# A change to a kernel

A Trainium2 kernel in Tile. Each change is traced through the code before it is run; then its result is given, and at the end why.

## The inputs

From the reference program:

~~~python
D_MODEL = 1024
BATCH = 1
SEQ = 256
DEPTH = 2
GRID_W = 64
CTX_LEN = 256
HEAD_DIM = 64
BRANCH_WIDTH = 512
N_BRANCH = 3
SGU_GROUPS = 4
SGU_GROUP_DIM = BRANCH_WIDTH // SGU_GROUPS
SGU_CHUNK = 128
SWA_Q_HEADS = BRANCH_WIDTH // HEAD_DIM
SWA_KV_HEADS = 2
SWA_GROUP = SWA_Q_HEADS // SWA_KV_HEADS
SWA_WINDOW = 128
SWA_BLOCK = 128
ROPE_BASE = 10000.0
GLA_HEADS = 4
GLA_DK = 64
GLA_DV = BRANCH_WIDTH // GLA_HEADS
GLA_RANK = 16
GLA_NORMALIZER = 16.0
GLA_CHUNK = 64
FFN_DIM = 4 * D_MODEL
EPS = 1e-6
IN_SPLITS = (
    BRANCH_WIDTH, BRANCH_WIDTH,
    SWA_Q_HEADS * HEAD_DIM, SWA_KV_HEADS * HEAD_DIM, SWA_KV_HEADS * HEAD_DIM,
    GLA_HEADS * GLA_DK, GLA_HEADS * GLA_DK, BRANCH_WIDTH, BRANCH_WIDTH,
    GLA_RANK, GLA_RANK,
    N_BRANCH * D_MODEL,
)
IN_DIM = sum(IN_SPLITS)
kernel_name = 'hybrid_gated_dit_block'
_first_inputs = setup_inputs
_narrow_inputs = setup_inputs
~~~

The reference program's inputs, by name, type and shape:

~~~text
x: float32 [1, 256, 1024]
c: float32 [1, 1024]
ctx: float32 [1, 256, 1024]
c_ctx: float32 [1024]
w_ada: float32 [2, 1024, 6144]
b_ada: float32 [2, 6144]
w_in: float32 [2, 1024, 6432]
q_norm: float32 [2, 64]
k_norm: float32 [2, 64]
sink: float32 [2, 8]
sgu_norm: float32 [2, 512]
w_sgu: float32 [2, 4, 128, 128]
b_sgu: float32 [2, 4, 128]
w_gate_f: float32 [2, 16, 256]
b_gate_f: float32 [2, 256]
w_gate_b: float32 [2, 16, 256]
b_gate_b: float32 [2, 256]
gla_norm: float32 [2, 128]
w_br: float32 [2, 3, 512, 1024]
w_o: float32 [2, 1024, 1024]
w_ff1: float32 [2, 1024, 4096]
w_ff2: float32 [2, 4096, 1024]
~~~

## The kernel

This version passes the check below. Parts that the changes do not touch are left out, as marked.

~~~python
import numpy as np
import concourse.bacc as bacc
import concourse.bass as bass
import concourse.tile as tile
from concourse import mybir
from concourse.bass_utils import run_bass_kernel_spmd
from concourse.masks import make_identity
F32 = mybir.dt.float32
F32R = mybir.dt.float32r
BF16 = mybir.dt.bfloat16
U8 = mybir.dt.uint8
AF = mybir.ActivationFunctionType
ALU = mybir.AluOpType
AX = mybir.AxisListType
P = 128
D = 1024
KT = D // P
SEQ = 256
DEPTH = 2
HD = 64
NH = 8
NKV = 2
BW = 512
FF = 4096
GRID_W = 64
EPS = 1e-6
CONST_GELU = float(np.sqrt(2.0 / np.pi))
C_U, C_VA, C_QB, C_KB, C_QC, C_KC, C_VC, C_RC, C_Z, C_G = (
    0, 512, 1024, 1536, 1792, 2048, 2304, 2816, 3328, 3360)
SPLIT_AHEAD = 2
# ... lines 31 to 33 left out
    def bgroup(mat, c0, n):
        for kk in range(0, KT, 2):
            out.append(("B", mat, c0, n, kk))
    def agroup(mat, r0, ns):
        for n in ns:
            out.append(("A", mat, r0, n * P))
# ... lines 40 to 49 left out
    def branch(b):
        for n in range(KT):
            out.append(("A", "w_in", 0, C_G + b * D + n * P))
            if n % 2 == 1:
                out.append(("R", b, n // 2))
# ... lines 55 to 69 left out
FFN_ORDER = [(1, 0, range(8)),
# ... lines 71 to 73 left out
LAT_FIRST = 4
ADA_START = ((0, 1024), (512, 1536))
BR_ORDER = [(1, 0), (1, 0)]
V_ORDER = [(C_VC, C_VA), (C_VA, C_VC)]
START_ORDER = [("B", "w_ada", c0, 512, kk) for cs in ADA_START for kk in range(0, KT, 2) for c0 in cs]
# ... lines 79 to 81 left out
START_ORDER += [("B", "w_in", C_QB, 512, kk) for kk in range(0, KT, 2)]
START_RAW = range(1, 28, 2)
def chunk_cols(spec):
    return 2 * spec[3] if spec[0] == "B" else 1024
def pack_weights(w):
    parts = []
    for l in range(DEPTH):
        win = w["w_in"][l]
        mats = {"w_in": win, "w_ada": w["w_ada"][l], "w_o": w["w_o"][l],
                "w_ff1": w["w_ff1"][l], "w_ff2": w["w_ff2"][l],
                "w_kvz": np.concatenate([win[:, C_KB:C_KB + 256], win[:, C_Z:C_Z + 32]], 1)}
        for s in layer_chunks(l):
            if s[0] == "B":
                _, m, c0, n, kk = s
                a = mats[m][kk * P:(kk + 2) * P, c0:c0 + n].reshape(2, P, n).transpose(1, 0, 2)
            elif s[0] == "A":
                _, m, r0, c0 = s
                a = mats[m][r0:r0 + D, c0:c0 + P].reshape(KT, P, P).transpose(1, 0, 2)
            else:
                _, b, n2 = s
                a = w["w_br"][l][b][:, n2 * 256:(n2 + 1) * 256].reshape(4, P, 2, P).transpose(1, 2, 0, 3)
            parts.append(np.ascontiguousarray(a).reshape(-1))
    return np.concatenate(parts)
def ada_tasks(l):
    if l == 0:
        return [(0, n, (0, 1)) for n in range(16, 48)]
    return [(1, n, (0, 1) if n < 16 else (0,)) for n in range(48)]
def shape_constants():
    t = np.arange(SEQ)
    nf = HD // 4
    freqs = (10000.0 ** (-np.arange(nf, dtype=np.float32) / nf)).astype(np.float32)
    cos = np.zeros((SEQ, HD), np.float32)
    sin = np.zeros((SEQ, HD), np.float32)
    for half, pos in ((0, t // GRID_W), (1, t % GRID_W)):
        ang = pos.astype(np.float32)[:, None] * freqs[None, :]
        c, s = np.cos(ang), np.sin(ang)
        o = half * 32
        cos[:, o:o + nf] = c
        cos[:, o + nf:o + 2 * nf] = c
        sin[:, o:o + nf] = s
        sin[:, o + nf:o + 2 * nf] = -s
    rope = np.stack([cos, sin], 0).reshape(2, 2, P, HD).transpose(2, 0, 1, 3)
    i = np.arange(P)[:, None]
    j = np.arange(P)[None, :]
    m0 = np.where(j <= i, 0.0, -1e30)
    m1 = np.where(j >= i, 0.0, -1e30)
    m, ll = i, j
    same = (m // 64) == (ll // 64)
    mi = m % 64
    li = ll % 64
    tri = np.zeros((6, P, P), np.float32)
    tri[TRI_D1F] = same * ((mi <= li) * 1.0 - (mi <= 32) * 1.0)
    tri[TRI_D1B] = same * ((mi >= li) * 1.0 - (mi >= 31) * 1.0)
    tri[TRI_LF] = same * (mi <= li)
    tri[TRI_LB] = same * (mi >= li)
    tri[TRI_D2F] = same * (mi > li)
    tri[TRI_D2B] = same * (mi < li)
    tri /= 16.0
    ind = ((i // 64) == np.arange(2)[None, :]) / 16.0
    sel = np.stack([same & (mi <= li), same & (mi >= li)], 0)
    big = np.concatenate([
        m0, m1,
        ind,
        sel.transpose(1, 0, 2).reshape(P, -1),
    ], 1).astype(np.float32)
    comb = np.zeros((34, 4), np.float32)
    for r, c in ((32, 0), (33, 1), (0, 2), (1, 3), (2, 2), (3, 3)):
        comb[r, c] = 1.0
    return {"rope": np.ascontiguousarray(rope.astype(np.float32)),
            "consts": np.ascontiguousarray(big), "comb": comb,
            "tri": np.ascontiguousarray(tri.transpose(1, 0, 2).reshape(P, -1))}
LAT = {
       "ada": 1.5, "x0": 5.0, "x1": 8.5, "half": 3.0, "kv_lat": 6.0, "kv_ctx": 4.5, "kv_out": 0.7, "q_lat": 7.5,
       "q_ctx": 5.0, "q_out": 1.0, "s_lat": 4.2, "s_ctx": 3.4, "p_lat": 2.6, "p_ctx": 2.0, "po": 1.0,
       "va0": 4.0, "va": 4.0, "u": 1.5, "mix": 1.0, "gwait": 0.0, "1gwait": 3.0, "gates": 11.0, "g1": 5.0,
       "g2": 1.5, "g3": 1.0, "g1s": 3.0, "g4": 1.8, "1g4": 7.0, "states": 8.0, "on": 4.0, "c": 1.2,
       "c_out": 1.5, "acc": 3.5, "rstd": 2.5, "rstd0": 2.0, "mod": 2.0,
       "0states": 15.2, "0s_lat": 2.83, "0mix": 1.68, "1acc": 4.66, "1s_lat": 3.91, "0g2": 1.26, "0va0": 5.01,
       "0g1s": 1.3, "1c_out": 5.35, "1on": 1.16, "1g3": 1.81, "1rstd": 2.81, "1q_lat": 12.96, "0on": 7.57,
       "1kv_out": 1.27, "0va": 5.21, "0kv_out": 0.85, "0c": 0.84, "0acc": 2.06, "0q_lat": 3.7, "1gates": 8.0,
       "0g3": 0.72, "0rstd": 1.09, "0mod": 1.91, "1g1": 4.47, "1po": 1.96, "1g1s": 2.85, "1p_lat": 2.51,
       "1g2": 1.38, "0kv_ctx": 11.97, "0u": 1.97, "0c_out": 1.17, "1mix": 1.69, "0q_out": 0.59, "0q_ctx": 3.0,
       "0p_ctx": 2.76, "0g1": 5.1, "0kv_lat": 5.88, "0p_lat": 3.64, "1states": 21.58, "1q_out": 1.38,
       "1mod": 0.72, "1va": 2.7, "1va0": 2.26, "0po": 1.02,
}
class Builder:
    def __init__(self, tc, a):
        self.tc, self.nc, self.a = tc, tc.nc, a
        self.clk = 0.0
        self.chains, self.spawned, self.flags = [], 0, set()
        self.l = 0
        self.work_held = False
        self.lo_pool = False
    def pools(self, st):
        tc = self.tc
        sb = lambda name, bufs: st.enter_context(tc.tile_pool(name=name, bufs=bufs))
        ps = lambda name, bufs: st.enter_context(
            tc.tile_pool(name=name, bufs=bufs, space=bass.MemoryType.PSUM))
        self.cp = sb("const", 1)
        self.wp = sb("weights", 3)
        self.gp = sb("big", 8)
        self.tp = sb("trans", 6)
        self.bp = sb("back", 4)
        self.sp = sb("small", 2)
        self.pmm = ps("pmm", 4)
        self.psm = ps("psm", 2)
        self.psc = ps("psc", 2)
    def big(self, shape, dt=F32, name="big"):
        return self.gp.tile(shape, dt, tag="g8", name=name)
    def work(self, shape, dt=F32, name="work"):
        return self.gp.tile(shape, dt, tag="work", bufs=1, name=name)
    def pair(self, nt, name):
        if nt == 512:
            return [self.big([P, 4, nt], F32R, name=f"{name}{p}") for p in range(2)]
        t = self.big([P, 2, 4, nt], F32R, name=name)
        return [t[:, 0], t[:, 1]]
    def halves(self, nt, name, dt=F32):
        if nt == 512:
            return [self.big([P, 4, nt], dt, name=f"{name}{i}") for i in range(2)]
        t = self.big([P, 8, nt], dt, name=name)
        return [t[:, 0:4], t[:, 4:8]]
    def tr(self, n=512, name="t"):
        return self.tp.tile([P, n], F32, tag="t2k", name=name)
    def trb(self, n=512, name="tb"):
        return self.bp.tile([P, n], F32, tag="b2k", name=name)
    def small(self, n, name):
        if name not in ("mx", "nm", "lsum"):
            return self.sp.tile([P, 8], F32, tag="r" if name[0] == "r" else "ss", bufs=3, name=name)[:, :n]
        return self.sp.tile([P, n], F32, tag="sm_" + name, name=name)
    def mm_bank(self):
        return self.pmm.tile([P, 512], F32, tag="mm", name="mm")
    def sm_bank(self):
        return self.psm.tile([P, 512], F32, tag="sm", name="sm")
    def sc_bank(self):
        return self.psc.tile([P, 512], F32, tag="sc", name="sc")
    def start_stream(self):
        self.specs = [s for l in range(DEPTH) for s in layer_chunks(l)]
        self.offs = np.concatenate([[0], np.cumsum([P * chunk_cols(s) for s in self.specs])]).tolist()
        self.split = {}
        self.emitted = 0
        self.used = 0
        self.bg = []
        self.bg_rate = 0.0
        self.bg_acc = 0.0
    def emit_chunk(self):
        nc, i = self.nc, self.emitted
        self.emitted += 1
        n = chunk_cols(self.specs[i])
        if i in START_RAW:
            raw = self.tp.tile([P, 1024], F32, tag="t4k", bufs=4, name="raw")
        else:
            raw = self.wp.tile([P, 1024], F32, tag="raw", bufs=4, name="raw")
# ... lines 234 to 238 left out
        hi = self.wp.tile([P, 1024], F32R, tag="whi", name="whi")
        lo = self.wp.tile([P, 1024], F32R, tag="wlo", name="wlo")
        nc.scalar.copy(hi[:, :n], raw[:, :n])
        eng = nc.gpsimd if self.lo_pool and i % 2 == 1 else nc.vector
        eng.tensor_tensor(lo[:, :n], raw[:, :n], hi[:, :n].bitcast(F32), op=ALU.subtract)
        self.split[i] = (hi, lo)
    def chunk(self, spec):
        i = self.used
        assert self.specs[i] == spec, (self.specs[i], spec)
        self.used += 1
        while self.emitted < min(i + 1 + SPLIT_AHEAD, len(self.specs)):
            self.emit_chunk()
        self.bg_acc += self.bg_rate
        while self.bg_acc >= 1.0 and self.bg:
            self.bg.pop(0)()
            self.bg_acc -= 1.0
        return self.split.pop(i)
    def mm(self, out, lhsT, rhs, start, stop):
        self.clk += np.prod(rhs.shape[1:]) * (2 if rhs.dtype == F32 else 1) / 2400.0
        self.nc.tensor.matmul(out, lhsT, rhs, start=start, stop=stop)
    def transpose(self, out, src):
        self.clk += 2 * src.shape[0] / 2400.0
        self.nc.tensor.transpose(out, src, self.ident)
    def spawn(self, gen, lat=0.0):
        self.chains.append([self.clk + lat, self.spawned, gen])
        self.spawned += 1
    def run(self, main):
        idle = 0
        while main is not None or self.chains:
            due = min(self.chains) if self.chains else None
            if due is None or due[0] > self.clk:
                if main is not None:
                    try:
                        if next(main) is not False:
                            idle = 0
                            continue
# ... lines 275 to 286 left out
    def lat(self, name):
        return LAT.get(f"{self.l}{name}", LAT.get(name))
    def until(self, *flags):
        while not all(f in self.flags for f in flags):
            yield 0.3
    def need(self, *flags):
        while not all(f in self.flags for f in flags):
            yield False
    def split_hl(self, hi, lo, src):
        self.nc.scalar.copy(hi, src)
        self.nc.vector.tensor_tensor(lo, src, hi.bitcast(F32), op=ALU.subtract)
    def rstd(self, ss, n, scale, eps, name):
        nc = self.nc
        r = self.small(n, "r" + name)
        nc.vector.tensor_scalar(r, ss, scale, eps, op0=ALU.mult, op1=ALU.add)
        nc.gpsimd.tensor_tensor(r, r, self.mhalf[:, :n], op=ALU.pow)
        return r
    def gelu2(self, ps, n):
        nc = self.nc
        x2 = self.trb(name="gx2")
        nc.scalar.activation(x2[:, :n], ps, AF.Square)
        nc.gpsimd.tensor_scalar(x2[:, :n], x2[:, :n], 0.044715, 1.0, op0=ALU.mult, op1=ALU.add)
        nc.vector.tensor_tensor(x2[:, :n], ps, x2[:, :n], op=ALU.mult)
        nc.scalar.activation(x2[:, :n], x2[:, :n], AF.Tanh, scale=CONST_GELU)
        g = self.trb(name="gl")
        nc.vector.scalar_tensor_tensor(g[:, :n], x2[:, :n], 1.0, ps, op0=ALU.add, op1=ALU.mult)
        return g, x2
    def load_constants(self):
        nc, cp, a = self.nc, self.cp, self.a
        self.ident = cp.tile([P, P], F32, name="ident")
        make_identity(nc, self.ident)
        self.identb = cp.tile([P, P], BF16, name="identb")
        nc.vector.tensor_copy(self.identb, self.ident)
        self.ones = cp.tile([P, P], F32, name="ones")
        nc.vector.memset(self.ones, 1.0)
        self.mhalf = cp.tile([P, 8], F32, name="mhalf")
        nc.vector.memset(self.mhalf, -0.5)
        self.ada = [cp.tile([P, 2, 48], F32, name=f"ada{l}") for l in range(DEPTH)]
        self.bada = cp.tile([P, DEPTH, 48], F32, name="bada")
        nc.scalar.dma_start(self.bada, a["b_adaf"])
    def load_constants2(self):
        nc, cp, a = self.nc, self.cp, self.a
        cst = self.big([P, 514], name="cst")
        nc.sync.dma_start(cst, a["consts"])
        self.maskb = cp.tile([P, 2, P], BF16, name="maskb")
        nc.vector.tensor_copy(self.maskb.rearrange("p a b -> p (a b)"), cst[:, 0:256])
        self.ind = cp.tile([P, 2], F32R, name="ind")
        nc.vector.tensor_copy(self.ind, cst[:, 256:258])
        self.selm = cp.tile([P, 2, P], U8, name="selm")
        nc.vector.tensor_copy(self.selm.rearrange("p a b -> p (a b)"), cst[:, 258:514])
    def layer_params(self, l):
        nc, cp, a = self.nc, self.cp, self.a
        pb = cp.tile([P, 648], F32, tag="parb", name="parb")
        nc.sync.dma_start(pb, a["par_b"][l].partition_broadcast(P))
        pf = cp.tile([P, 5], F32, tag="parf", name="parf")
        nc.sync.dma_start(pf, a["par_f"][l])
        self.qg, self.kg = pb[:, 0:64], pb[:, 64:128]
        self.sink, self.bsgu = pb[:, 128:136], pb[:, 136:648]
        self.sgain = pf[:, 0:4]
        self.nsink = cp.tile([P, 8], F32, tag="nsink", name="nsink")
        nc.vector.tensor_scalar(self.nsink, self.sink, -1.0, None, op0=ALU.mult)
        self.ggain = cp.tile([P, 1], F32, tag="ggain", name="ggain")
        nc.vector.tensor_scalar(self.ggain, pf[:, 4:5], 0.5, None, op0=ALU.mult)
        self.ropeg = {}
        ropeg = cp.tile([P, 2, 2, 2, HD], F32, tag="ph_w", name="ropeg")
        rope = self.tp.tile([P, 2, 2, HD], F32, tag="t2k", name="rope")
        nc.sync.dma_start(rope, a["rope"])
        for nm, g in (("q", self.qg), ("k", self.kg)):
            t = ropeg[:, len(self.ropeg)]
            nc.vector.tensor_tensor(t.rearrange("p a b d -> p (a b) d"),
                                    rope.rearrange("p a b d -> p (a b) d"),
                                    g.unsqueeze(1).to_broadcast([P, 4, HD]), op=ALU.mult)
            self.ropeg[nm] = t
        self.wsT = cp.tile([P, 4, P], F32, tag="ph_s", name="wsT")
        nc.sync.dma_start(self.wsT, a["wsT"][l])
    def cond_setup(self):
        nc, cp, a = self.nc, self.cp, self.a
        cT = cp.tile([P, 16], F32, name="cT").rearrange("p (k c) -> p k c", c=2)
        nc.sync.dma_start(cT, a["condT"])
        th = cp.tile([P, 16], F32, name="cth")
# ... lines 367 to 371 left out
        self.csil2 = cp.tile([P, KT, 4], F32R, name="csil2")
        self.split_hl(self.csil2[:, :, 0:2], self.csil2[:, :, 2:4], thv)
        self.comb = cp.tile([34, 4], F32, name="comb")
        nc.scalar.dma_start(self.comb, a["comb"])
    def cond_rows(self):
        nc = self.nc
        self.sil = self.cp.tile([P, 2, D], F32, name="sil")
        nc.sync.dma_start(self.sil, self.a["cond"].partition_broadcast(P))
        for c in range(2):
            for i in range(2):
                v = self.sil[:, c, i * 512:(i + 1) * 512]
                th = self.trb(name="silt")
                nc.scalar.activation(th, v, AF.Tanh, scale=0.5)
                nc.vector.scalar_tensor_tensor(v, th, 1.0, v, op0=ALU.add, op1=ALU.mult)
    def ada_finish(self, l, part, nc_):
        nc = self.nc
        s = slice(part * 8, part * 8 + 8)
        o = r = self.ada[l][:, :nc_, s]
        b = self.bada[:, l, s].unsqueeze(1).to_broadcast([P, nc_, 8])
        if part in (1, 4):
            nc.vector.scalar_tensor_tensor(o, r, 1.0, b, op0=ALU.add, op1=ALU.add)
        else:
            nc.vector.tensor_tensor(o, r, b, op=ALU.add)
            if part == 2:
                nc.vector.tensor_scalar(o, o, 0.5, None, op0=ALU.mult)
    def ada_task(self, l, n, conds):
        nc = self.nc
        raw = self.wp.tile([P, D], F32, tag="raw", bufs=4, name="adaw")
        nc.sync.dma_start(raw, self.a["w_adaT"][l, n])
        for c in conds:
            junk = self.bp.tile([P, D], BF16, tag="b2k", name="junk")
            nc.vector.scalar_tensor_tensor(junk, raw, 0.5, self.sil[:, c], op0=ALU.mult, op1=ALU.mult,
                                           accum_out=self.ada[l][:, c, n:n + 1])
        if n % 8 == 7:
            self.ada_finish(l, n // 8, len(conds))
    def norm_start(self):
        return self.tr(name="acc")[:, :SEQ]
    def norm_add(self, acc, xk, k):
        nc = self.nc
        if k == 0:
            nc.scalar.activation(acc, xk, AF.Square)
            return
        sq = self.bp.tile([P, SEQ], F32, tag="b1k", bufs=2, name="sq")
        nc.scalar.activation(sq, xk, AF.Square)
        nc.vector.tensor_tensor(acc, acc, sq, op=ALU.add)
    def norm_rows(self, acc=None, st=None, lat="rstd"):
        nc = self.nc
        if st is None:
            st = self.sm_bank()
            for t in range(2):
                self.mm(st[:, t:t + 1], acc[:, t * P:(t + 1) * P], self.ones[:, 0:1], True, True)
        r = self.rstd(st[:, :2], 2, 1.0 / D, EPS, "n")
        dgs = self.tr(name="dg").rearrange("p (t q) -> p t q", q=P)
# ... lines 425 to 427 left out
        R = self.sm_bank()
        for t in range(2):
            self.mm(R[:, t * P:(t + 1) * P], self.ones, dgs[:, t], True, True)
        return R
    def now(self, gen):
        while True:
            try:
                next(gen)
            except StopIteration as e:
                return e.value
# ... lines 438 to 451 left out
    def new_h(self):
        return [[self.gp.tile([P, 4, 512], F32R, tag="h", bufs=4, name=f"h{p}{i}") for i in range(2)]
                for p in range(2)]
    def proj_b(self, mat, c0, n, h, tts, sub=None):
        ps = {t: self.mm_bank() for t in tts}
        for kc in range(4):
            hi, lo = self.chunk(("B", mat, c0, n, 2 * kc))
            for t in tts:
                f = 0 if sub is None or t not in sub else sub[t]
                for kk in range(2):
# ... lines 462 to 466 left out
                    o = ps[t][:, f:n]
                    self.mm(o, hh, wh, k == 0, False)
                    self.mm(o, hh, wl, False, False)
                    self.mm(o, hl, wh, False, k == KT - 1)
                yield
        return ps
    def proj_a(self, spec, act, c0, c1, nk=KT, off=0, w=None, ps=None, ks=None):
# ... lines 474 to 478 left out
        for k in range(nk) if ks is None else ks:
            xh, xl = act(k)
            xh, xl = xh[:, c0:c1], xl[:, c0:c1]
            c = off + k * P
            self.mm(o, hi[:, c:c + P], xh, k == 0, False)
            self.mm(o, hi[:, c:c + P], xl, False, False)
            self.mm(o, lo[:, c:c + P], xh, False, k == nk - 1)
            if k % step == step - 1:
                yield
        return ps
    def proj_as(self, specs, act, c0, c1, use):
        early, late = range(KT - 2), range(KT - 2, KT)
        ws = [self.chunk(s) for s in specs[:2]]
        ps = []
        for w in ws:
            ps.append((yield from self.proj_a(None, act, c0, c1, w=w, ks=early)))
        for n, s in enumerate(specs):
            if n < 2:
                yield from self.proj_a(None, act, c0, c1, w=ws[n], ps=ps[n], ks=late)
                use(n, ps[n])
            else:
                use(n, (yield from self.proj_a(s, act, c0, c1)))
    def kv_chain(self, l, tiles, kvzs, KTt, V, zT):
        nc = self.nc
        for tt in tiles:
# ... lines 504 to 516 left out
            KS = t.rearrange("p (v l u d) -> p v l u d", v=2, l=2, u=2)
# ... lines 518 to 535 left out
    def head_rope(self, xn, t1, t2, nh, tt, nm):
        nc = self.nc
        g = self.ropeg[nm]
        hd = lambda t: t.rearrange("p (h d) -> p h d", h=nh)
        rot = lambda t: t.rearrange("p (h s b d) -> p (h s) b d", h=nh, s=2, b=2)
        nc.gpsimd.tensor_tensor(hd(t1), hd(xn), g[:, 0, tt].unsqueeze(1).to_broadcast([P, nh, HD]), op=ALU.mult)
        nc.vector.tensor_tensor(hd(t2), hd(xn), g[:, 1, tt].unsqueeze(1).to_broadcast([P, nh, HD]), op=ALU.mult)
        for q in range(2):
            nc.vector.tensor_tensor(rot(xn)[:, :, q], rot(t1)[:, :, q], rot(t2)[:, :, 1 - q], op=ALU.add)
    def q_chain(self, l, tiles, order, Q4, QTs):
        nc = self.nc
        for tt in tiles:
# ... lines 548 to 561 left out
            for hf, t in ((0, t1), (1, t2)):
                hs = slice(hf * 4, hf * 4 + 4)
                QS = t.rearrange("p (h l d) -> p h l d", h=4, l=2)
# ... lines 565 to 569 left out
            QT = self.tp.tile([P, 8, P], F32R, tag="t4k", bufs=4, name="QT")
            for hf, t in ((0, t1), (1, t2)):
                hs = slice(hf * 4, hf * 4 + 4)
                QS = t.rearrange("p (h l d) -> p h l d", h=4, l=2)
# ... lines 574 to 580 left out
    def att_chain(self, l, pairs, left, QTs, KTt, V, BT):
        nc = self.nc
        while pairs:
# ... lines 584 to 588 left out
            QT = QTs[tt]
            kv = hp // 2
            Pt = self.tp.tile([P, 2, 512], F32, tag="t4k", bufs=4, name="Pt")
# ... lines 592 to 594 left out
            for u in range(2):
                h = hp * 2 + u
                S = self.sc_bank()
                o = S[:, k0:512]
                self.mm(o, QT[:, h], KTt[:, kv * 2, k0:512], True, False)
                self.mm(o, QT[:, h], KTt[:, kv * 2 + 1, k0:512], False, not lat)
                if lat:
                    mc = 1 if tt == 0 else 0
                    self.mm(S[:, mc * P:(mc + 1) * P], self.identb, self.maskb[:, tt], False, True)
                nc.vector.reduce_max(mx[:, u:u + 1], o, axis=AX.X)
                nc.vector.scalar_tensor_tensor(nm[:, u:u + 1], mx[:, u:u + 1], -0.125, self.nsink[:, h:h + 1],
# ... lines 606 to 619 left out
            while self.work_held or self.clk < self.sm_free:
                yield 0.2
            self.work_held = True
            PT = self.work([P, 2, 4, 2, P], F32R, name="PT")
            for u in range(2):
# ... lines 625 to 633 left out
            for x in range(2):
                for kc in kcs:
                    self.mm(po[:, :256], V[:, kc, kv], PT[:, x, kc].rearrange("p u t -> p (u t)"),
                            x == 0 and kc == kcs[0], x == 1 and kc == 3)
            self.work_held = False
            self.sm_free = self.clk + self.lat("po")
            bot = self.tr(name="bot")
# ... lines 641 to 647 left out
    def sgu_v(self, l, h, tts, vn):
        nc = self.nc
        ps = yield from self.proj_b("w_in", C_VA, 512, h, tts)
        for t in tts:
            g, sq = self.gelu2(ps[t], 512)
            nc.scalar.activation(sq, g, AF.Square)
            ss = self.small(4, "vss")
            nc.vector.tensor_reduce(ss, sq.rearrange("p (g d) -> p g d", g=4), axis=AX.X, op=ALU.add)
            r = self.rstd(ss, 4, 1.0 / P, 4 * EPS, "v")
            nc.vector.tensor_tensor(vn[:, t], g.rearrange("p (g d) -> p g d", g=4),
                                    r.unsqueeze(2).to_broadcast([P, 4, P]), op=ALU.mult)
        return self.clk + self.lat("va") * len(tts) + self.lat("va0")
    def sgu(self, l, h, tts, vn, due, A):
# ... lines 661 to 663 left out
        def mix(j, gu):
            s = self.sm_bank()
            for t in tts:
                self.mm(s[:, t * P:(t + 1) * P], vn[:, t, j], self.wsT[:, j], True, True)
            w = self.trb(name="sw")
            nc.vector.scalar_tensor_tensor(
# ... lines 670 to 683 left out
    def act_of(self, h):
        return lambda k: (h[0][k // 4][:, k % 4], h[1][k // 4][:, k % 4])
    def gla_gates(self, s, zT):
        nc = self.nc
        out, pls, abs_ = [], [], []
        for ci in range(2):
            tt = s * 2 + ci
            pl = self.sc_bank()
            self.mm(pl, zT[:, tt * P:(tt + 1) * P], self.wg, True, True)
            pls.append(pl)
            abs_.append(self.tr(name="gab"))
# ... lines 695 to 699 left out
        for ci in range(2):
            ab = abs_[ci]
            nc.vector.scalar_tensor_tensor(ab, pls[ci], 0.0, ab, op0=ALU.min, op1=ALU.subtract)
            gh = self.tp.tile([P, 512], F32R, tag="t2k", name="gh")
            gl = self.tp.tile([P, 512], F32R, tag="t2k", name="gl_")
# ... lines 705 to 707 left out
    def gla_tile(self, tt, ci, g2, qk, v, full, E, dec, Ast, qinT, ahead):
        nc = self.nc
        def cums(which, ps):
            pv = ps.rearrange("p (h r d) -> p h r d", h=4, r=2)
            for r in range(2):
                tr = self.tri[:, which + r]
                for x, g in enumerate(g2):
                    gv = g.rearrange("p (h r d) -> p h r d", h=4, r=2)
                    self.mm(pv[:, :, r], tr, gv[:, :, r], x == 0, x == 1)
            return ps
        W = self.work([P, 4, 512], name="glaw")
# ... lines 719 to 734 left out
        for hh in range(4):
            for x, g in enumerate(g2):
                self.mm(pd[:, hh * 2:hh * 2 + 2], g[:, hh * P:(hh + 1) * P], self.ind, x == 0, x == 1)
        nc.scalar.activation(dec[:, ci * 2:ci * 2 + 2, :],
                             pd[:, :8].rearrange("p (h c) -> p c h", c=2), AF.Exp)
        if full:
            yield self.lat("g1")
            T = W
            for i in range(2):
# ... lines 744 to 748 left out
                else:
                    nc.scalar.copy(T[:, i], pt)
            yield self.lat("g2")
            pss = []
            for r in range(2):
                ps = self.sc_bank()
                for hh in range(4):
                    self.mm(ps[:, hh * P:(hh + 1) * P], T[r * 64:r * 64 + 64, 1, hh * P:(hh + 1) * P],
                            T[r * 64:r * 64 + 64, 0, hh * P:(hh + 1) * P], True, True)
                pss.append(ps)
            pt = self.sm_bank()
# ... lines 760 to 771 left out
            nc.gpsimd.tensor_tensor(Ast[:, ci], Ast[:, ci], Ab, op=ALU.add)
            yield self.lat("g3")
        else:
            yield self.lat("g1s")
        for cc in range(2):
            c = ci * 2 + cc
# ... lines 778 to 782 left out
            for hh in range(4):
                self.mm(ps[:, hh * P:(hh + 1) * P], W[rows, 3, hh * P:(hh + 1) * P],
                        v[rows, tt, hh * P:(hh + 1) * P], True, True)
            if fd is not None:
                nc.scalar.copy(fd, ps[0:64])
            if bd is not None:
                nc.scalar.copy(bd, ps[64:128])
        if ahead is not None:
            ahead()
        yield self.lat("g4")
    def gla_step(self, dst, src, dec, rows):
        nc = self.nc
        for hh in range(4):
            cs = slice(hh * P, (hh + 1) * P)
            nc.vector.scalar_tensor_tensor(dst[:, cs], src[:, cs], dec[:, hh:hh + 1], dst[:, cs],
                                           op0=ALU.mult, op1=ALU.add)
    def gla_chain(self, l, qk, v, zT, last, on):
        nc = self.nc
        F, B = slice(0, 64), slice(64, 128)
        yield from self.until(f"{l}att")
        self.wg = self.cp.tile([33, 512], F32, tag="ph_w", name="wg")
        nc.sync.dma_start(self.wg, self.a["wg"][l])
        trif = self.tp.tile([P, 6 * P], F32, tag="t4k", bufs=4, name="trif")
        nc.sync.dma_start(trif, self.a["tri"])
        self.tri = self.cp.tile([P, 6, P], F32R, tag="ph_r", name="tri")
        nc.vector.tensor_copy(self.tri.rearrange("p a b -> p (a b)"), trif)
        yield from self.until(f"{l}qk", f"{l}v", f"{l}A3")
        fin = self.cp.tile([P, 512], F32, tag="ph_s", name="fin")
        gates = [None, None]
        yield self.lat("gwait")
        gates[1] = self.gla_gates(1, zT)
        yield self.lat("gates")
        for s in (1, 0):
            full = s == 0 or not last
            St = self.big([P, 4, 512], name="St")
            dec = self.sp.tile([P, 4, 4], F32, tag="dec", bufs=2, name="dec")
            Ast = qinT = None
            if full:
                Ast, qinT = [self.tp.tile([P, 2, 512], F32, tag="t4k", bufs=4, name=f"gla{i}") for i in "AQ"]
            def E(c):
                f = St[F, c + 1] if c < 3 else (fin[F] if s == 1 else None)
                b = St[B, c - 1] if c > 0 else (fin[B] if s == 1 else None)
                return f, b
            if s == 0:
                nc.scalar.copy(St[F, 0], fin[F])
                nc.scalar.copy(St[B, 3], fin[B])
            else:
                nc.gpsimd.memset(St[F, 0], 0.0)
                nc.gpsimd.memset(St[B, 3], 0.0)
            def ahead():
                gates[0] = self.gla_gates(0, zT)
            for ci in range(2):
                yield from self.gla_tile(s * 2 + ci, ci, gates[s][ci], qk, v, full, E, dec, Ast, qinT,
                                         ahead if s == 1 and ci == 1 else None)
                for c in (2 * ci, 2 * ci + 1):
                    f, _ = E(c)
                    if f is not None and (s == 0 or c > 0):
                        self.gla_step(f, St[F, c], dec[F, c], F)
            for c in range(3, -1, -1):
                _, b = E(c)
                if b is not None and (s == 0 or c < 3):
                    self.gla_step(b, St[B, c], dec[B, c], B)
            if not full:
                continue
            yield self.lat("states")
            for ci in range(2):
                tt = s * 2 + ci
                o = self.sc_bank()
                for hh in range(4):
                    cs = slice(hh * P, (hh + 1) * P)
                    self.mm(o[:, cs], Ast[:, ci, cs], v[:, tt, cs], True, False)
                    for cc in range(2):
                        self.mm(o[cc * 64:cc * 64 + 64, cs],
                                qinT[:, ci, hh * P + cc * 64:hh * P + cc * 64 + 64],
                                St[:, ci * 2 + cc, cs], False, True)
                sq = self.tr(name="osq")
                nc.scalar.activation(sq, o, AF.Square)
                ss = self.small(4, "oss")
                nc.vector.tensor_reduce(ss, sq.rearrange("p (h d) -> p h d", h=4), axis=AX.X, op=ALU.add)
                r = self.rstd(ss, 4, 1.0 / P, 64 * EPS, "o")
                nc.vector.tensor_tensor(Ast[:, ci].rearrange("p (h d) -> p h d", h=4),
                                        o.rearrange("p (h d) -> p h d", h=4),
                                        r.unsqueeze(2).to_broadcast([P, 4, P]), op=ALU.mult)
            on[s] = Ast
        yield self.lat("on")
        self.flags.add(f"{l}on")
    def gla_out(self, l, h, on, tts, C):
        nc = self.nc
        nt = len(tts) * P
        s2 = self.big([P, 4, 512], name="s2")
        for j in range(4):
            pr = yield from self.proj_a(("A", "w_in", 0, C_RC + j * P), self.act_of(h), 0, nt)
            th = self.trb(name="rth")
            nc.scalar.activation(th[:, :nt], pr[:, :nt], AF.Tanh, scale=0.5)
            nc.vector.scalar_tensor_tensor(s2[:, j, :nt], th[:, :nt], 1.0, pr[:, :nt], op0=ALU.add, op1=ALU.mult)
        C += self.pair(nt, "C")
        def chain():
            yield from self.until(f"{l}on")
            for t in tts:
                pt = self.sm_bank()
                for hh in range(4):
                    self.transpose(pt[:, hh * P:(hh + 1) * P], on[t // 2][:, t % 2, hh * P:(hh + 1) * P])
                c = self.trb(name="cout")
                cv = c.rearrange("p (h t) -> p h t", h=4)
                ts = slice(t * P, (t + 1) * P)
                nc.vector.scalar_tensor_tensor(cv, pt.rearrange("p (h t) -> p h t", h=4), self.ggain[:, 0:1],
                                               s2[:, :, ts], op0=ALU.mult, op1=ALU.mult)
                self.split_hl(C[0][:, :, ts], C[1][:, :, ts], cv)
                yield self.lat("c")
            yield self.lat("c_out")
            self.flags.add(f"{l}C")
        self.spawn(chain(), 0.5)
    def merge(self, l, b, h, br, nt, merged, m, first, wait=()):
        nc = self.nc
        ths = {}
        for n in range(KT + 1):
            if n < KT:
                pg = yield from self.proj_a(("A", "w_in", 0, C_G + b * D + n * P), self.act_of(h), 0, nt)
                ths[n] = self.trb(name="gth")
                nc.scalar.activation(ths[n][:, :nt], pg[:, :nt], AF.Tanh, scale=0.5)
            if n % 2 == 1:
                w = self.chunk(("R", b, n // 2))
            if n == 1:
                yield from self.need(*wait)
            if n > 0:
                yield from self.gated(n - 1, br, w, ths.pop(n - 1), nt, merged, m, first)
    def gated(self, n, br, w, th, nt, merged, m, first):
        nc = self.nc
        pp = yield from self.proj_a(None, lambda k: (br[0][:, k], br[1][:, k]), 0, nt, nk=4,
                                    off=(n % 2) * 512, w=w)
        mg = merged[n // 4][:, n % 4, :nt]
        if first:
            nc.vector.scalar_tensor_tensor(mg, th[:, :nt], 1.0, pp[:, :nt], op0=ALU.add, op1=ALU.mult)
            return
        nc.vector.scalar_tensor_tensor(th[:, :nt], th[:, :nt], 1.0, pp[:, :nt], op0=ALU.add, op1=ALU.mult)
        (nc.vector if m is not None and n >= KT - 2 else nc.gpsimd).tensor_tensor(mg, mg, th[:, :nt], op=ALU.add)
        if m is not None:
            self.split_hl(m[0][n // 4][:, n % 4, :nt], m[1][n // 4][:, n % 4, :nt], mg)
    def norm_chain(self, acc, l, s, x, part, h, flag):
        R = yield from self.norm_rows(acc)
        self.modulate(l, s, x, part, h, R)
        yield self.lat("mod")
        self.flags.add(flag)
    def layer(self, l, x, h):
        nc = self.nc
        self.l = l
        self.lo_pool = False
        last = l == DEPTH - 1
        tts = [0, 1] if last else [0, 1, 2, 3]
        streams = [0] if last else [0, 1]
        nt = len(tts) * P
        order = [0, 1] if last else [2, 3, 0, 1]
        kvzs = self.big([P, 4, 288], name="kvz")
        KTt = self.big([P, 4, 512], F32R, name="KTt")
        V = self.cp.tile([P, 4, 2, P], F32R, tag="ph_r", name="V")
        zT = self.cp.tile([33, 512], F32, tag="zT", name="zT")
        nc.vector.memset(zT[32:33, :], 1.0)
        Q4 = self.big([P, len(tts), 512], name="Q4")
        BT = self.big([P, 4, 512], name="BT")
        QTs = {}
        left = {t: 4 for t in tts}
        left["all"] = 4 * len(tts)
        pairs = [(t, hp) for t in order for hp in range(4)]
        self.sm_free = 0.0
        kvo = [2, 3, 0, 1] if not last else [0, 1, 2, 3]
        def kv_ready(ps):
            for t in kvo:
                nc.scalar.copy(kvzs[:, t], ps[t][:, :288])
            for i in range(2):
                self.spawn(self.kv_chain(l, kvo[i::2], kvzs, KTt, V, zT), 0.1)
        def q_ready(ps):
            ts = [t for t in order if t in ps]
            for t in ts:
                nc.scalar.copy(Q4[:, t], ps[t])
            self.spawn(self.q_chain(l, ts, order, Q4, QTs), 0.1)
        if l == 0:
            yield from self.start(h, kv_ready, q_ready)
        else:
            q_ready((yield from self.proj_b("w_in", C_QB, 512, h, tts)))
            ps = yield from self.proj_b("w_kvz", 0, 288, h, [0, 1, 2, 3])
            kv_ready(ps)
        for i in range(2):
            self.spawn(self.att_chain(l, pairs, left, QTs, KTt, V, BT), 0.1)
        qk = self.big([P, 4, 512], name="qk")
        ps = yield from self.proj_b("w_in", C_QC, 512, h, [0, 1, 2, 3], {2: 256, 3: 256} if last else None)
        for t in range(4):
            f = 256 if last and t >= 2 else 0
            nc.scalar.copy(qk[:, t, f:], ps[t][:, f:])
        self.flags.add(f"{l}qk")
        yield from self.need(*[f"{l}kv{t}" for t in range(4)])
        on = {}
        for c0 in V_ORDER[l]:
            if c0 == C_VA:
                vn = self.big([P, 4, 4, P], name="vn")
                due = yield from self.sgu_v(l, h, tts, vn)
                continue
            v = self.big([P, 4, 512], name="v")
            ps = yield from self.proj_b("w_in", C_VC, 512, h, [0, 1, 2, 3])
            for t in range(4):
                nc.scalar.copy(v[:, t], ps[t])
            self.flags.add(f"{l}v")
            self.spawn(self.gla_chain(l, qk, v, zT, last, on), 0.1)
        A = []
        yield from self.sgu(l, h, tts, vn, due, A)
        yield from self.need(f"{l}att")
        if l == 0:
            self.bg_rate = 0.7
        merged = self.halves(nt, "mg")
        for i, b in enumerate(BR_ORDER[l]):
            if b == 0:
                yield from self.merge(l, b, h, A, nt, merged, None, i == 0, [f"{l}A{j}" for j in range(4)])
                continue
            Bo = self.pair(nt, "B")
            for s in streams:
                cs = slice(s * SEQ, s * SEQ + SEQ)
                self.split_hl(Bo[0][:, :, cs], Bo[1][:, :, cs], BT[:, :, cs])
            yield from self.merge(l, b, h, Bo, nt, merged, None, i == 0)
        yield from self.need(f"{l}on")
        self.lo_pool = True
        C = []
        yield from self.gla_out(l, h, on, tts, C)
        m = [self.halves(nt, f"m{p}", F32R) for p in range(2)]
        yield from self.merge(l, 2, h, C, nt, merged, m, False, [f"{l}C"])
        self.bg_rate = 0.0
        if x is None:
            x = self.load_x()
        h2 = self.new_h()
        for s in streams:
            cs = slice(s * SEQ, s * SEQ + SEQ)
            st = self.norm_start()
            def use(n, ps):
                nc.vector.scalar_tensor_tensor(x[s][:, n], ps[:, cs], self.ada[l][:, s, 16 + n:17 + n],
                                               x[s][:, n], op0=ALU.mult, op1=ALU.add)
                self.norm_add(st, x[s][:, n], n)
                if last:
                    xn, sc = x[s][:, n], self.ada[l][:, s, 32 + n:33 + n]
                    hi, lo = h2[0][n // 4][:, n % 4, :SEQ], h2[1][n // 4][:, n % 4, :SEQ]
                    nc.scalar.activation(hi, xn, AF.Copy, scale=sc)
                    nc.vector.scalar_tensor_tensor(lo, xn, sc, hi.bitcast(F32), op0=ALU.mult, op1=ALU.subtract)
            yield from self.proj_as([("A", "w_o", 0, n * P) for n in range(KT)], self.act_of(m),
                                    cs.start, cs.stop, use)
            if not last:
                self.spawn(self.norm_chain(st, l, s, x[s], 3, h2, f"{l}h{s}"), self.lat("acc"))
        if last:
            sh = self.ada[l][:, 0, 24:32]
            for i in range(2):
                hi, lo = h2[0][i][:, :, SEQ:SEQ + 2], h2[1][i][:, :, SEQ:SEQ + 2]
                si = sh[:, i * 4:i * 4 + 4].unsqueeze(2).to_broadcast([P, 4, 2])
                nc.vector.tensor_copy(hi, si)
                nc.vector.tensor_tensor(lo, si, hi.bitcast(F32), op=ALU.subtract)
            Rb = self.tr(name="Rb")[:, :SEQ]
            def rows():
                R = yield from self.norm_rows(st)
                nc.scalar.copy(Rb, R[:, :SEQ])
                self.flags.add("R")
            self.spawn(rows(), self.lat("acc"))
        def hidden(fg, j, ps):
            r = self.trb(name="ffr")
            if last:
                b = self.small(1, "ffb")
                nc.vector.tensor_copy(b, ps[:, nt:nt + 1])
                nc.vector.tensor_tensor(r[:, :nt], ps[:, :nt], Rb, op=ALU.mult)
                nc.scalar.activation(r[:, :nt], r[:, :nt], AF.Relu, bias=b)
            else:
                nc.scalar.activation(r[:, :nt], ps[:, :nt], AF.Relu)
            hi = fg[0][j // 4][:, j % 4, :nt]
            lo = fg[1][j // 4][:, j % 4, :nt]
            nc.scalar.activation(hi, r[:, :nt], AF.Square)
            nc.gpsimd.tensor_tensor(r[:, :nt], r[:, :nt], r[:, :nt], op=ALU.mult)
            nc.vector.tensor_tensor(lo, r[:, :nt], hi.bitcast(F32), op=ALU.subtract)
        f = {}
        hn = None
        made = []
        if not last:
            yield from self.need(f"{l}h0")
        for kind, g, js in FFN_ORDER:
            if g == 1:
                self.bg_rate = 1.1
            if kind == 1:
                if js[0] == 0:
                    f[g] = [[None, None], [None, None]]
                for i in sorted({j // 4 for j in js}):
                    f[g][0][i], f[g][1][i] = self.pair(nt, "f")
                spec = lambda j: ("A", "w_ff1", 0, (g * 8 + j) * P)
                lat = {}
                if g == 0 and js[0] == 0 and not last:
                    for j in range(LAT_FIRST):
                        lat[j] = yield from self.proj_a(spec(j), self.act_of(h2), 0, SEQ)
                    yield from self.need(f"{l}h1")
                for j in js:
                    if j in lat:
                        ps = yield from self.proj_a(spec(j), self.act_of(h2), SEQ, 2 * SEQ, ps=lat[j])
                    else:
                        ps = yield from self.proj_a(spec(j), self.act_of(h2), 0, nt + 2 if last else nt)
                    made.append((j, ps))
                    if last and "R" not in self.flags:
                        if len(made) < 3:
                            continue
                        yield from self.need("R")
                    for j_, ps in made:
                        hidden(f[g], j_, ps)
                    made = []
                continue
            final = g == 3
            if final and not last:
                hn = self.new_h()
                self.layer_params(l + 1)
            for ss in ([[0], [1]] if final and not last else [streams]):
                st = self.norm_start() if hn is not None else None
                def use(n, ps):
                    for s in ss:
                        nc.vector.scalar_tensor_tensor(x[s][:, n], ps[:, s * SEQ:(s + 1) * SEQ],
                                                       self.ada[l][:, s, 40 + n:41 + n], x[s][:, n],
                                                       op0=ALU.mult, op1=ALU.add)
                    if hn is not None:
                        self.norm_add(st, x[ss[0]][:, n], n)
                    if final and last:
                        nc.scalar.dma_start(self.a["out"][n * P:(n + 1) * P, :], x[0][:, n])
                yield from self.proj_as([("A", "w_ff2", g * D, n * P) for n in range(KT)], self.act_of(f[g]),
                                        ss[0] * SEQ, (ss[-1] + 1) * SEQ, use)
                if hn is not None:
                    self.spawn(self.norm_chain(st, l + 1, ss[0], x[ss[0]], 0, hn, f"{l}hn{ss[0]}"), self.lat("acc"))
        if hn is not None:
            yield from self.need(f"{l}hn0")
        return x, hn
    def load_x(self):
        x = []
        for s in range(2):
            t = self.big([P, KT, SEQ], name="x")
            self.nc.scalar.dma_start(t, self.a["xT"][s])
            x.append(t)
        return x
    def norm_start0(self, s, x, R):
        nc = self.nc
        acc = None
        for k in range(0, KT, 2):
            sq = self.tr(name="sq2")
            nc.scalar.activation(sq, x[:, k:k + 2, :].rearrange("p k t -> p (k t)"), AF.Square)
            if acc is None:
                acc = sq
            else:
                nc.vector.tensor_tensor(acc, acc, sq, op=ALU.add)
        nc.vector.tensor_tensor(acc[:, :SEQ], acc[:, :SEQ], acc[:, SEQ:], op=ALU.add)
        yield self.lat(f"x{s}")
        st = self.sm_bank()
        for t in range(2):
            self.mm(st[:, t:t + 1], acc[:, t * P:(t + 1) * P], self.ones[:, 0:1], True, True)
        R0 = yield from self.norm_rows(st=st, lat="rstd0")
        nc.scalar.copy(R, R0[:, :SEQ])
        self.flags.add(f"R{s}")
    def ada_half(self, i):
        nc = self.nc
        ps = [self.sc_bank() for _ in range(2)]
        rows = self.tp.tile([34, 512], F32, tag="t2k", name="adarow")
        nc.gpsimd.memset(rows, 0.0)
        for kc in range(4):
            for j, c0 in enumerate(ADA_START[i]):
                w, wl = self.chunk(("B", "w_ada", c0, 512, 2 * kc))
                for kk in range(2):
                    k = 2 * kc + kk
                    c = slice(kk * 512, kk * 512 + 512)
                    if j == 0:
                        self.mm(ps[0][32:34], self.csil[:, k], w[:, c], k == 0, k == KT - 1)
                        self.clk += 0.43
                    else:
                        self.mm(ps[1][:4], self.csil2[:, k], w[:, c], k == 0, False)
                        self.mm(ps[1][:4], self.csil2[:, k], wl[:, c], False, k == KT - 1)
                yield
        nc.scalar.copy(rows[32:34], ps[0][32:34])
        nc.vector.tensor_copy(rows[:4], ps[1][:4])
        self.spawn(self.ada_rows(i, rows), self.lat("ada"))
    def ada_rows(self, i, rows):
        nc = self.nc
        out = self.sm_bank()
        ov = out[:, :16].rearrange("p (n c) -> p n c", c=4)
        for j in range(4):
            self.mm(ov[:, j, :], rows[:, j * P:(j + 1) * P], self.comb, True, True)
        for j, c0 in enumerate(ADA_START[i]):
            n0 = c0 // P
            o = self.ada[0][:, :, n0:n0 + 4]
            b = self.bada[:, 0, n0:n0 + 4].unsqueeze(1).to_broadcast([P, 2, 4])
# ... lines 1164 to 1170 left out
    def start(self, h, kv_ready, q_ready):
# ... lines 1172 to 1206 left out
        def part(mat, c0, n, kk, outs, tts):
            hi, lo = self.chunk(("B", mat, c0, n, kk))
            for t in tts:
                for i in range(2):
                    k = kk + i
                    hh = h[0][k // 4][:, k % 4, t * P:(t + 1) * P]
                    hl = h[1][k // 4][:, k % 4, t * P:(t + 1) * P]
                    o, c = outs[t][:, :n], slice(i * n, (i + 1) * n)
                    self.mm(o, hh, hi[:, c], k == 0, False)
                    self.mm(o, hh, lo[:, c], False, False)
                    self.mm(o, hl, hi[:, c], False, k == KT - 1)
                yield
        kvp = lambda kk: part("w_kvz", 0, 288, kk, ps["kv"], range(4))
# ... lines 1220 to 1232 left out
    def build(self, st):
        self.pools(st)
        self.start_stream()
        self.load_constants()
        self.cond_setup()
        h = self.new_h()
        self.bg = [(lambda t=t: self.ada_task(*t)) for t in ada_tasks(0) + ada_tasks(1)]
        self.run(self.main(h))
        assert not self.bg
    def main(self, h):
        x, h = yield from self.layer(0, None, h)
        yield from self.layer(1, x, h)
# ... lines 1245 to 1270 left out
def build_program(nc, arrays):
    from contextlib import ExitStack
    a = {}
    for name, v in arrays.items():
        a[name] = nc.dram_tensor(name, v.shape, mybir.dt.from_np(v.dtype), kind="ExternalInput").ap()
    a["out"] = nc.dram_tensor("out", (D, SEQ), F32, kind="ExternalOutput").ap()
    with tile.TileContext(nc, schedule_with_timeline_sim=True) as tc:
        with ExitStack() as st:
            st.enter_context(tc.manual_schedule(engines={mybir.EngineType.PE, mybir.EngineType.SP}))
            Builder(tc, a).build(st)
def kernel(**inputs):
    arrays = device_inputs(inputs)
    nc = bacc.Bacc("TRN2", target_bir_lowering=False, num_devices=1)
    build_program(nc, arrays)
    r = run_bass_kernel_spmd(nc, [arrays], core_ids=[0])
    out = r.results[0]["out"]
    return np.ascontiguousarray(out.T).reshape(1, SEQ, D)
~~~

## The check

Each version is built for the chip and then run in the instruction-level simulator with its race detector on. The run must end, and the outputs must be finite and agree with the reference within bounds. A version can fail by a data race, a semaphore race, a deadlock, NaN or inf, wrong values, a read of memory that it has not written, or a refusal by the build. The simulator fills memory that was never written with NaN and refuses most reads of bytes that still belong to an earlier tile. Tile gives a tile its slot at its first write; tiles of one tag take their slots in the order in which the code first writes them, while other ready work may be reordered; a deadlock over slots is found when the kernel is built. The race detector takes semaphore waits and drains, with what follows from them, as order. Queue order serves between TensorE's matmuls and transposes, except in the row-tile case below; on another engine it does not order a compute instruction's write after an earlier compute instruction's read, whatever the distance. It also counts as data races, when nothing orders them, two engines on one PSUM bank and 32-partition quadrant, reads included; two matmuls from different row tiles of one tiling mode into one bank and quadrant; and two Pool instructions in which different Q7 cores both read or both write the same 16 partitions, the cores being counted from each operand's start partition. A wait on an engine's compute instruction covers its earlier compute instructions. Most reads of SBUF or PSUM bytes last written under another tensor's name are refused, padding included.

## Change 1, to the kernel above

~~~diff
--- before.py
+++ after.py
@@ -864,6 +864,8 @@
                                         o.rearrange("p (h d) -> p h d", h=4),
                                         r.unsqueeze(2).to_broadcast([P, 4, P]), op=ALU.mult)
             on[s] = Ast
+            if s == 1:
+                yield 4.5
         yield self.lat("on")
         self.flags.add(f"{l}on")
     def gla_out(self, l, h, on, tts, C):
@@ -1004,6 +1006,7 @@
         m = [self.halves(nt, f"m{p}", F32R) for p in range(2)]
         yield from self.merge(l, 2, h, C, nt, merged, m, False, [f"{l}C"])
         self.bg_rate = 0.0
+        self.lo_pool = False
         if x is None:
             x = self.load_x()
         h2 = self.new_h()
@@ -1058,6 +1061,7 @@
         for kind, g, js in FFN_ORDER:
             if g == 1:
                 self.bg_rate = 1.1
+                self.lo_pool = True
             if kind == 1:
                 if js[0] == 0:
                     f[g] = [[None, None], [None, None]]
@@ -1085,6 +1089,7 @@
                 continue
             final = g == 3
             if final and not last:
+                self.lo_pool = False
                 hn = self.new_h()
                 self.layer_params(l + 1)
             for ss in ([[0], [1]] if final and not last else [streams]):
~~~

### Trace

1. The diff, hunk by hunk.
 - `gla_chain`: `if s == 1: yield 4.5` after `on[s] = Ast`. It delays the second pass of `for s in (1, 0)` on the builder's clock, so it moves TensorE order and the first writes of the next `St` (tag g8), `dec`, `Ast`/`qinT` (t4k).
 - `layer`, after the third merge: `self.lo_pool = False`.
 - FFN loop, `g == 1`: `self.lo_pool = True`.
 - Final FFN group of layer 0: `self.lo_pool = False`. The last three choose the engine that writes `lo` (tag wlo). No shape, tag or index changes.

2. Is a yield of 4.5 legal in this generator? `run` is partly left out, but the same generator already does `yield self.lat("states")`, a number, while chains such as `until` yield 0.3. A float is the form in use, and 4.5 becomes a later due time.

3. In which layer does it act? Layer 0: `last` False, so `full = s == 0 or not last` is True for s=1, and the yield is met once. s=0: test false. Layer 1: s=1 gives full False, and `if not full: continue` skips past it. So one delay, in layer 0 only.

4. What is held across it? `gates[0]` was made by `ahead` in tile ci=1 of s=1: two `gh` and two `gl` in t2k, four of six slots. Those four were already held across `states`, 15.2. Main is by then in the merges, whose temporaries are `trb` (b2k), and background `ada_task` uses raw and b2k. `osq` and `gab` are finished before the pause. No printed user of t2k is starved by the pause.

5. Does it disturb g8, eight slots? Live in the layer 0 merges: qk, v, two for Bo, two for merged, two for A if the left-out part of `sgu` uses `pair`, and St. That is nine by name, so the last ones share over time. With nt=512 a gate projection is 8·3·512/2400 = 5.1 and `gated` 4·3·512/2400 = 2.6, hence 7.7 per n. `gated(4)`, the first writer of merged[1], ends near 5.1+5·7.7 = 43.6 of main's clock. Bo is last read near 5.1+8·7.7 = 66.7.

6. The chain reaches `on[1]` after gates 11, two tiles of about 8.9 and states 15.2, about 44, plus its start after A3 and overshoots. Next `St` thus comes near merged[1]. Could the pause swap them? It moves `St` later only, away from being before merged[1] and nearer Bo's release at 66.7. A wait of `St` on Bo therefore has less TensorE work of the chain queued ahead of Bo's last reader. The sum does not give exact positions, since `run` and `sgu` are partly unseen; the direction is favourable, not proved exact.

7. Can main run past the chain to a new g8 allocation? `yield from self.need(f"{l}on")` precedes `gla_out`, which allocates s2 and C. The flag is added only after both s passes. The merge of branch 0 allocates no big tile. So no cycle arises from the later finish.

8. PSUM in the pause: `o` is read by the Square and by the tensor_tensor before the yield in code, and its sc bank rotates by tag. Tile orders reuse by dependency. Accumulation groups are not split: the `hh` loop is complete before the yield.

9. `fin` and St: `nc.scalar.copy(St[F, 0], fin[F])` follows the pause; `fin` was written by the last `gla_step`s of s=1. Tag ph_s is next used by layer 1's `wsT`, called in `layer_params(l + 1)`, much later. Same data.

10. lo_pool. `eng = nc.gpsimd if self.lo_pool and i % 2 == 1 else nc.vector`. For an odd chunk i emitted between the third merge and g=1, the subtraction moves to VectorE. Operands raw, hi, lo are SBUF, partition 0, F32R output: already VectorE's form for even i. Both inputs start in quadrant 0, so the Trainium skill's hang condition on two SBUF inputs in different quadrants is not met.

11. Setting True at g=1: odd chunks use Pool again, the earlier behaviour there. Layer 0's g=3 final clears it; layer 1 leaves it True to the end. Chunks are emitted up to two ahead, so the switch may catch different indices, yet each chunk is written once, whole `[:, :n]`, by one engine. Tile tracks semaphores for either engine. Slots of wlo are taken in the same chunk order. Only PE and SP are manually ordered, so VectorE's extra work follows readiness.

12. Weighing: the engine switches are value-neutral and ordered by tile dependencies. The riskiest access is the delayed first write of the second `St`; `yield from self.need(f"{l}on")` keeps main from taking g8 slots ahead of it, and the delay goes toward Bo's release. A slot deadlock stays the residual risk. Forecast: it passes.

Verdict before the run: it passes the check (chance of passing: 86 in 100).

### Result

The version deadlocked.

~~~text
DeadlockException: Deadlock detected!
Tile St_2922 (needed by I-2926, InstTensorCopy from kernel.py::827) is waiting for a slot of tag 'g8' of pool 'big' (bufs=8); all of that tag's slots are held by A0_2038, A1_2039, B0_2286, B1_2287, mg0_2284, mg1_2285, qk_825, v_1273.
Tile whi_3131 (needed by I-3133, InstTensorCopy from kernel.py::241) is waiting for a slot of tag 'whi' (without tag= or offset=, a tile's tag is its name) of pool 'weights' (bufs=3); all of that tag's slots are held by whi_2837, whi_2905, whi_3038.
Tile raw_3260 (needed by I-3261, InstDMACopy from kernel.py::235) is waiting for a slot of tag 'raw' (without tag= or offset=, a tile's tag is its name) of pool 'weights' (bufs=4); all of that tag's slots are held by adaw_3135, adaw_3227, raw_3129, raw_3221.
Tile sm_3080 (needed by I-3081, InstMatmult from kernel.py::258) is waiting for a slot of tag 'sm' (without tag= or offset=, a tile's tag is its name) of pool 'psm' (bufs=2); all of that tag's slots are held by sm_3022, sm_3028.
If the tiles on a line above must be live at the same time, raise bufs= for their tag or give some of them another tag.
  line 1289, in kernel: build_program(nc, arrays)
  line 1282, in build_program: with tile.TileContext(nc, schedule_with_timeline_sim=True) as tc:
~~~

## Trying a fix

St_2922, the second `St` of layer 0, waits in the copy from `fin[F]`; all eight g8 slots are held: A, B and mg pairs, qk and v. `mg1_2285` is among them, so its first write, in `gated(4)`, came before `St_2922`'s. Then only Bo's release after `gated(7)` of branch 1 can serve `St`. TensorE's order is fixed, and the second pass's matmuls stand ahead of that reader. `sm_3022` and `sm_3028`, six apart, are likely the `cc` banks whose copies into `St` cannot run; `I-3081` then stops TensorE. `yield 4.5` set it off: step 6 called a later `St` favourable, yet it let mg1 overtake it. A repair can put `St`'s first write before the pause; mg1 can then wait for Bo with four mm banks and four `th` tiles. Another g8 slot would cost SBUF.

~~~diff
--- before.py
+++ after.py
@@ -813,7 +813,15 @@
         gates[1] = self.gla_gates(1, zT)
         yield self.lat("gates")
+        def seeded():
+            t = self.big([P, 4, 512], name="St")
+            nc.scalar.copy(t[F, 0], fin[F])
+            nc.scalar.copy(t[B, 3], fin[B])
+            return t
         for s in (1, 0):
             full = s == 0 or not last
-            St = self.big([P, 4, 512], name="St")
+            if s == 1:
+                St = self.big([P, 4, 512], name="St")
+            elif last:
+                St = seeded()
             dec = self.sp.tile([P, 4, 4], F32, tag="dec", bufs=2, name="dec")
             Ast = qinT = None
@@ -824,8 +832,5 @@
                 b = St[B, c - 1] if c > 0 else (fin[B] if s == 1 else None)
                 return f, b
-            if s == 0:
-                nc.scalar.copy(St[F, 0], fin[F])
-                nc.scalar.copy(St[B, 3], fin[B])
-            else:
+            if s == 1:
                 nc.gpsimd.memset(St[F, 0], 0.0)
                 nc.gpsimd.memset(St[B, 3], 0.0)
@@ -866,4 +871,5 @@
             on[s] = Ast
             if s == 1:
+                St = seeded()
                 yield 4.5
         yield self.lat("on")
~~~

The second `St` is now first written where the passing version wrote it, right after the last reads of the first `St`, whose slot it takes. mg1 follows and can wait for Bo, as `gated(4)` to `gated(7)` fill exactly four mm banks. `fin` is final by then, and layer 1 seeds at the pass's start as before. The pause still delays the pass's TensorE work; that new interleaving, with b2k shared with `junk`, is the remaining risk of a second deadlock. Chance of passing: 83 in 100.

The patched version passed the check.

The run confirms that the build now orders all instructions with the pause kept; the patched version was not run on a chip. It cures the fault: `St` gets its slot before `mg1` again. It gives up only the delay of that first write and its two copies. That `sm_3022` and `sm_3028` are the `cc` banks rests on left-out lines, and no run tested the `lo_pool` lines alone.

## Why change 1 failed

The deciding rule is stated with the check: a slot of a tag goes at the first write, and first writes keep the order of the code.

Before the change no yield stood between the s=1 `o` matmuls, the last readers of the first `St`, and `nc.scalar.copy(St[F, 0], fin[F])`. Main could not put a first write between them, so the freed slot went to the second `St`.

On a chip. The build stops while the instructions are being ordered, so no program exists and nothing reaches a chip.

The trace in hindsight. Step 6 failed. Step 5 had found nine tiles for eight slots, and step 6 put `St` "near merged[1]", yet it called a later `St`, "away from being before merged[1]", favourable. That is the dangerous direction. It never asked whether a yield had stood between the first `St`'s last read and the second's first write.

Step 7 looked for big tiles newly allocated, although a slot is taken at first write and `mg1`'s comes in `gated(4)`. So `need(f"{l}on")` in step 12 closes nothing here.

Step 5's 66.7, which step 6 relies on, is also off. The last trip of `merge` has no gate projection, so B's last read falls near 5.1 + 7·7.7 + 2.6 = 61.6, before the chain's own matmuls are added. The 43.6 stands.

The `lo_pool` steps agree with the run, since the patched version keeps those lines and passes.

To carry over. When a yield is added or lengthened in a generator that shares a full slot tag, find which first write by another chain can now fall ahead of a tile's first write in that generator, whether before or after the last read of the tile whose slot it takes. Then check whether the displaced tile can get a slot without PE passing matmuls that depend on it.
